# A change to a kernel

A Trainium2 kernel in Tile. Each change is traced through the code before it is run; then its result is given, and at the end why.

## The inputs

From the reference program:

~~~python
D_MODEL = 1024
BATCH = 1
SEQ = 512
DEPTH = 2
GRID_W = 64
CTX_LEN = 256
N_EVEN = (DEPTH + 1) // 2
N_ODD = DEPTH // 2
EPS = 1e-6
FOURIER_GROUPS = 4
FOURIER_GROUP_DIM = 128
FOURIER_WIDTH = FOURIER_GROUPS * FOURIER_GROUP_DIM
CONV_GROUPS = 4
CONV_WIDTH = 512
CONV_K = 3
EVEN_IN = FOURIER_WIDTH + 3 * CONV_WIDTH
EVEN_OUT = FOURIER_WIDTH + CONV_WIDTH
N_HEADS = 16
N_KV_HEADS = 4
GQA_GROUP = N_HEADS // N_KV_HEADS
HEAD_DIM = 64
Q_DIM = N_HEADS * HEAD_DIM
KV_DIM = N_KV_HEADS * HEAD_DIM
QKV_OUT = Q_DIM + 2 * KV_DIM
WINDOW = 128
ATT_BLOCK = 128
ROPE_BASE = 10000.0
ROPE_PAIRS_PER_AXIS = HEAD_DIM // 4
NEG_INF = -1e30
N_GROUPS = 4
EXPERTS_PER_GROUP = 8
N_EXPERTS = N_GROUPS * EXPERTS_PER_GROUP
TOP_K = 2
D_FF_EXPERT = 512
MOE_BLOCK = 128
kernel_name = "hybrid_fourier_conv_swa_hmoe_dit"
_drawn_inputs = setup_inputs
def setup_inputs(seed: int = 0) -> dict:
    key = jax.random.key(seed)
    ks = jax.random.split(key, 24)
    D = D_MODEL
    def nrm(k, shape, s):
        return jax.random.normal(k, shape, jnp.float32) * s
    return {
        "x": nrm(ks[0], (BATCH, SEQ, D), 1.0),
        "c": nrm(ks[1], (BATCH, D), 1.0),
        "ctx": nrm(ks[2], (BATCH, CTX_LEN, D), 1.0),
        "c_ctx": nrm(ks[3], (D,), 1.0),
        "w_mod": nrm(ks[4], (DEPTH, D, 6 * D), 0.5 * D ** -0.5),
        "b_mod": nrm(ks[5], (DEPTH, 6 * D), 0.01),
        "norm_mix_g": 1.0 + nrm(ks[6], (DEPTH, D), 0.02),
        "norm_ffn_g": 1.0 + nrm(ks[7], (DEPTH, D), 0.02),
        "w_in_even": nrm(ks[8], (N_EVEN, D, EVEN_IN), D ** -0.5),
        "conv_w": nrm(ks[9], (N_EVEN, CONV_K, CONV_WIDTH), CONV_K ** -0.5),
        "w_out_even": nrm(ks[10], (N_EVEN, EVEN_OUT, D), EVEN_OUT ** -0.5),
        "w_qkv": nrm(ks[11], (N_ODD, D, QKV_OUT), D ** -0.5),
        "q_norm_g": 1.0 + nrm(ks[12], (N_ODD, HEAD_DIM), 0.02),
        "k_norm_g": 1.0 + nrm(ks[13], (N_ODD, HEAD_DIM), 0.02),
        "sink_logit": nrm(ks[14], (N_ODD, N_HEADS), 1.0),
        "w_o": nrm(ks[15], (N_ODD, Q_DIM, D), Q_DIM ** -0.5),
        "w_router_g": nrm(ks[16], (DEPTH, D, N_GROUPS), D ** -0.5),
        "b_router_g": nrm(ks[17], (DEPTH, N_GROUPS), 0.01),
        "w_router_e": nrm(ks[18], (DEPTH, D, N_EXPERTS), D ** -0.5),
        "b_router_e": nrm(ks[19], (DEPTH, N_EXPERTS), 0.01),
        "w1": nrm(ks[20], (DEPTH, N_EXPERTS, D, D_FF_EXPERT), D ** -0.5),
        "w3": nrm(ks[21], (DEPTH, N_EXPERTS, D, D_FF_EXPERT), D ** -0.5),
        "w2": nrm(ks[22], (DEPTH, N_EXPERTS, D_FF_EXPERT, D), D_FF_EXPERT ** -0.5),
    }
def setup_inputs(seed=0):
    import zlib
    import numpy as np
    out = dict(_drawn_inputs(seed))
    spreads = {}
    factors = {'ctx': 2.875,
     'b_mod': 2.83,
     'norm_mix_g': 3.422,
     'norm_ffn_g': 3.579,
     'q_norm_g': 23.656,
     'k_norm_g': 22.098,
     'sink_logit': 8.0,
     'b_router_g': 31.098,
     'b_router_e': 7.757}
    for name, (base, spread) in spreads.items():
        noise = np.random.default_rng([zlib.crc32(name.encode()), seed]).standard_normal(out[name].shape)
        drawn = base * np.exp(spread * noise) if base else spread * noise
        out[name] = __import__('jax').numpy.asarray(drawn.astype(out[name].dtype))
    for name, factor in factors.items():
        out[name] = (out[name] * factor).astype(out[name].dtype)
    return out
~~~

## The kernel

This version passes the check below. Parts that the changes do not touch are left out, as marked.

~~~python
import math
from contextlib import contextmanager
import numpy as np
import concourse.bass as bass
import concourse.tile as tile
from concourse import mybir
from concourse.bass import ds
F32 = mybir.dt.float32
F32R = mybir.dt.float32r
BF = mybir.dt.bfloat16
I32 = mybir.dt.int32
AF = mybir.ActivationFunctionType
ALU = mybir.AluOpType
AX = mybir.AxisListType
PSUM = bass.MemoryType.PSUM
DRAM = bass.MemoryType.DRAM
D = 1024
L = 512
LC = 256
NE = 32
# ... lines 21 to 24 left out
TWICE = 5
# ... lines 26 to 70 left out
def body(tc, I, out, upto=None, dbg=None):
    nc = tc.nc
    V, S, G, T, Y = nc.vector, nc.scalar, nc.gpsimd, nc.tensor, nc.sync
    def pool(name, bufs=1, side="left", space=None):
# ... lines 75 to 101 left out
    small = pool("small", 2)
# ... lines 103 to 119 left out
    epst = stat.tile([128, 1], F32, name="epst")
    V.memset(epst, EPS)
    rsq = stat.tile([128, 2, 4], F32, name="rsq")
    def slot(i, shape, dt=F32):
        return R0.tile(shape, dt, name=f"w{i}")
    def rstd_steps(ss, n, div, bias=None, out=None):
        v = small.tile([128, n], F32, name=f"rv{n}")
        V.tensor_scalar(v, ss, 1.0 / div, EPS if bias is None else bias, op0=ALU.mult, op1=ALU.add)
        s = small.tile([128, n], F32, name=f"rs{n}")
        S.activation(s, ss, AF.Sqrt, bias=epst if bias is None else bias, scale=1.0 / div)
        yield
        r = small.tile([128, n], F32, name=f"rr{n}")
        V.reciprocal(r, s)
        t = small.tile([128, n], F32, name=f"rt{n}")
        V.scalar_tensor_tensor(t, r, -0.5, r, op0=ALU.mult, op1=ALU.mult)
        V.tensor_mul(t, t, v)
        r2 = small.tile([128, n], F32, name=f"rq{n}") if out is None else out
        V.scalar_tensor_tensor(r2, t, 1.5, r, op0=ALU.add, op1=ALU.mult)
        yield r2
    def rstd_of(ss, n, div):
        return list(rstd_steps(ss, n, div))[-1]
    def rows_and_logits(m, xm, hq, a2, b2, ws, crow, route, h2dst, wk, psum):
        xv = xm.rearrange("t (p k) -> t k p", k=8)
        parts, last = isinstance(h2dst, list), m == route.NT - 1
        h2 = hq.tile([128, D], F32, name="h2", bufs=2 if parts else 3)
# ... lines 145 to 154 left out
        for hf in range(2):
# ... lines 156 to 169 left out
        if parts:
            hi, lo = h2dst[m]
# ... lines 172 to 189 left out
        def f(shape, dt=F32):
# ... lines 191 to 206 left out
    class Route:
# ... lines 208 to 249 left out
        def tiles(self, m0, m1):
# ... lines 251 to 261 left out
            def first():
                V.scalar_tensor_tensor(k.rearrange("p m g e -> p (m g) e"), d.rearrange("p m g e -> p (m g) e"), 0.0,
                                       K("ew")[:, None, :].to_broadcast([128, n * 4, 8]), op0=ALU.is_equal, op1=ALU.mult)
# ... lines 265 to 322 left out
        def rest(self, psum):
# ... lines 324 to 339 left out
            def experts():
                X = t([32, 32])
                xc = t([32, 1])
                V.scalar_tensor_tensor(X, place[0:32], K("pcol", 32), i32[0:32], op0=ALU.is_equal, op1=ALU.mult)
                V.tensor_reduce(xc, X, axis=AX.X, op=ALU.add)
# ... lines 345 to 362 left out
            if quads:
# ... lines 364 to 368 left out
                V.tensor_reduce(place, cmp, axis=AX.X, op=ALU.add)
# ... lines 370 to 379 left out
            V.tensor_reduce(nb, gt, axis=AX.X, op=ALU.add)
# ... lines 381 to 409 left out
            V.tensor_reduce(gs, eg, axis=AX.X, op=ALU.add)
# ... lines 411 to 414 left out
            V.tensor_reduce(dd, dm, axis=AX.X, op=ALU.add)
# ... lines 416 to 440 left out
            V.tensor_reduce(tot, lim, axis=AX.X, op=ALU.add)
# ... lines 442 to 444 left out
            for i in range(0, 32, 8):
                V.tensor_tensor(cmp_, ci[0:1, None, :].to_broadcast([1, 8, 32]),
                                K("iota", 1)[:, i:i + 8, None].to_broadcast([1, 8, 32]), op=ALU.is_le)
                V.tensor_reduce(ef[:, i:i + 8], cmp_, axis=AX.X, op=ALU.add)
# ... lines 449 to 485 left out
    def overflow(layer, NT, tb, wt, w7, w8, mps, near):
        n_it = tc_value(tb["tot"][0:1, 0:1], 0, 12)
        with tc.If(n_it > 0):
# ... lines 489 to 493 left out
            xo = w7[:, 0:D]
            V.memset(xo, 0.0)
            with tc.For_i(0, n_it, 1) as it:
# ... lines 497 to 509 left out
                xt = w7[:, D:2 * D].rearrange("p (k t) -> p k t", k=8)
                if near["h2"]:
                    for hf in range(2):
                        p = mps.tile([128, 4, 128], F32, name="tp", bufs=2)
                        for q4 in range(4):
                            for i in range(4 * NT):
                                T.matmul(p[:, q4, :], near["h2"][i % NT][i // (2 * NT)].rearrange("t (p k) -> t k p", k=8)[:, hf * 4 + q4, :].bitcast(F32), oh[:, i % (2 * NT), :],
# ... lines 517 to 520 left out
                else:
                    p = mps.tile([128, 2], F32, name="tp", bufs=2)
# ... lines 523 to 532 left out
                    G.indirect_dma_start(out=xo, out_offset=None, in_=h2_d, in_offset=bass.IndirectOffsetOnAxis(ap=gi[:, 0:1], axis=0),
                                         bounds_check=NT * 128 - 1, oob_is_err=False)
                    xv = xo.rearrange("t (p k) -> t k p", k=8)
                    for hf in range(2):
                        p = mps.tile([128, 4, 128], F32, name="tp", bufs=2)
# ... lines 538 to 540 left out
                ps = [mps.tile([128, 512], F32, name=f"p{i}") for i in range(2)]
# ... lines 542 to 546 left out
                h = w7[:, 3 * D:3 * D + 512]
# ... lines 548 to 550 left out
                p = mps.tile([128, 4, 128], F32, name="tp", bufs=2)
                for k in range(4):
                    T.transpose(p[:, k, :], hv[:, k, :], ident)
                ht = w7[:, 3 * D + 512:].rearrange("p (k t) -> p k t", k=4)
                V.tensor_copy(ht, p)
                yo = w7[:, 2 * D:3 * D]
                pz = [mps.tile([128, 512], F32, name=f"yp{i}") for i in range(2)]
# ... lines 558 to 565 left out
                for m in range(NT):
# ... lines 567 to 569 left out
                    p = mps.tile([128, 128], F32, name="tp", bufs=2)
                    T.transpose(p, oh[:, m], ident)
                    V.tensor_copy(oh[:, m], p)
                    for hf in range(2):
                        hs = slice(hf * 512, hf * 512 + 512)
                        p = mps.tile([128, 512], F32, name="cp", bufs=2)
# ... lines 576 to 578 left out
            if not near["late"]:
                for m in range(NT):
                    for hf in range(2):
                        near["done"](m, hf, None)
    def tc_value(ap, lo, hi):
        return nc.values_load(ap, min_val=lo, max_val=hi, skip_runtime_bounds_check_because="bounded by the shapes")
    def moe(layer, NT, tb, ring, mp, mps, near):
        nslot = len(ring)
        W = {}
        issued = []
# ... lines 589 to 594 left out
        last = order[-1]
        steps = [(j, NE // 2) if near["spill"] and j == TWICE else (j,) for j in order]
# ... lines 597 to 599 left out
        after = dict(zip(order, order[1:]))
# ... lines 601 to 605 left out
        late = nslot - 1
        at = list(range(late)) + [0, 1, 2, 3, late]
        for i in range(len(at), 3 * NE):
            at.append(at[i - nslot])
# ... lines 610 to 615 left out
        def load(n):
            while queue:
# ... lines 618 to 627 left out
                todo = []
                for ab in pair:
                    name, t = names[j][ab], ring[at[i + ab % 2]]
                    if wn == "w2" and j == last:
                        w = src[wn][layer, name].rearrange("o (p k) f -> (o p) k f", p=128)
                        v = t.rearrange("p (k f) -> p k f", k=4)
                        for h, a, b in ((0, 0, 4), (1, 0, 2), (1, 2, 4)) if NT == 4 else ((0, 0, 4), (1, 0, 4)):
                            hs = slice(h * 512, h * 512 + 512)
                            todo.append((h * 4 + a, v[:, a:b, hs], w[:, a:b, hs]))
                    else:
                        w = src[wn][layer, name].rearrange("o (p k) f -> (o p) (k f)", p=128)
                        for a, b in ((0, 4), (4, 6), (6, 8)) if wn == "w3" and j == last and NT == 4 else ((0, 4), (4, 8)):
                            todo.append((a, t[:, a * 512:b * 512], w[:, a * 512:b * 512]))
                    W[j, wn, ab] = t.rearrange("p (k f) -> p k f", k=8 if wn != "w2" else 4)
                if near["spill"] or i != late - 1:
                    todo.sort(key=lambda x: x[0])
                for _, t, w in todo:
                    issued.append(Y.dma_start(t, w).ins)
                    if j == last or 12 < len(issued) <= 24:
                        tc.add_manual_dep(issued[-1], issued[-2].name,
                                          mybir.DependencyInfo(mybir.DependencyClass.NoSync, mybir.DependencyReason.DATA), reason="order")
                    if len(issued) in near["held"]:
                        tc.add_manual_dep(issued[-1], near["held"][len(issued)].ins.name,
                                          mybir.DependencyInfo(mybir.DependencyClass.Sync, mybir.DependencyReason.DATA), reason="pace")
# ... lines 652 to 658 stand in the diff
                                 bounds_check=NT * 128 - 1, oob_is_err=False)
        def one_hot(j):
            OT[j] = mp.tile([128, NT * 128], F32R, name="ot", bufs=3 if near["h2"] else 2)
            for h in range(NT // 2):
                near["mark"] = V.tensor_scalar(OT[j][:, h * 256:h * 256 + 256], near["iota"], near["tok"][h][:, j:j + 1], None, op0=ALU.is_equal)
        def tokens_slots(j):
            p = mps.tile([128, 4, 128], F32, name="tp", bufs=2)
            for m in range(4):
                T.transpose(p[:, m, :], OT[j][:, m * 128:(m + 1) * 128].bitcast(F32), ident)
            oh = mp.tile([128, 4, 128], F32R, name="oh")
            S.copy(oh, p)
            return oh
        def take(oh, hf):
            if near["h2"]:
                if not hf:
                    near["xr"] = mp.tile([128, D], F32, name="xr")
                p = mps.tile([128, 512], F32, name="tp", bufs=2)
                ks = [(m, i) for m in range(2) for i in range(2)] + [(m, i) for i in range(2) for m in (2, 3)]
                for n, (m, i) in enumerate(ks):
                    T.matmul(p, oh[:, m, :], near["h2"][m][i][:, hf * 512:hf * 512 + 512], start=n == 0, stop=n == 7)
                S.copy(near["xr"][:, hf * 512:hf * 512 + 512], p)
            return near["xr" if near["h2"] else "xg"].rearrange("t (p k) -> t k p", k=8)
        def turn(j, xr, hf):
            p = mps.tile([128, 4, 128], F32, name="tp", bufs=2)
            for q in range(4):
                T.transpose(p[:, q, :], xr[:, hf * 4 + q, :], ident)
            if near["h2"]:
                for q in range(4):
                    modulate(X[j][:, hf * 4 + q, :], p[:, q, :], hf * 4 + q)
            else:
                S.copy(X[j][:, hf * 4:hf * 4 + 4, :], p)
        def modulate(out, p, k):
            return S.activation(out, p, AF.Identity, bias=near["md"][:, 0, k:k + 1], scale=near["md"][:, 1, k:k + 1])
        def rows(j, hf, py_, between=lambda: None):
            ys = py_[hf]
            hs = slice(hf * 512, hf * 512 + 512)
            if j == last and NT > 4:
                V.tensor_mul(ys, ys, near["xg"][:, hs])
            elif NT > 4:
                yc = mp.tile([128, 512], F32, name="sg", bufs=2)
                V.scalar_tensor_tensor(yc, ys, near["gsc"][:, j:j + 1], near["grow"][1][:, hs], op0=ALU.mult, op1=ALU.mult)
                V.scalar_tensor_tensor(ys, ys, tb["gs"][:, j:j + 1], near["grow"][0][:, hs], op0=ALU.mult, op1=ALU.mult)
                V.tensor_add(ys, ys, yc)
            elif j == last and hf:
                Yr[j, hf] = [mp.tile([128, 512], F32, name="sg", bufs=2)]
                V.scalar_tensor_tensor(Yr[j, hf][0], ys, tb["gs"][:, j:j + 1], near["grow"][0][:, hs], op0=ALU.mult, op1=ALU.mult)
                return between()
            else:
                V.scalar_tensor_tensor(ys, ys, tb["gs"][:, j:j + 1], near["grow"][0][:, hs], op0=ALU.mult, op1=ALU.mult)
            Yr[j, hf] = [mp.tile([128, 512], F32R, name=f"y{hf}{i}", bufs=2 if both else 1) for i in range(2)]
            hi = S.copy(Yr[j, hf][0], ys)
            between()
            V.tensor_sub(Yr[j, hf][1], ys, Yr[j, hf][0].bitcast(F32))
            return hi
        def add(js, hf, m):
            xs = near["x1"][m][:, hf * 512:hf * 512 + 512]
            p = mps.tile([128, 512], F32, name="cp", bufs=2)
            js = js if isinstance(js, tuple) else (js,)
            for n, j in enumerate(js):
                for i, y in enumerate(Yr[j, hf]):
                    ot = OT[j][:, m * 128:(m + 1) * 128]
                    T.matmul(p, ot if len(Yr[j, hf]) > 1 else ot.bitcast(F32), y, start=n == 0 and i == 0, stop=n == len(js) - 1 and y is Yr[j, hf][-1])
            return V.tensor_add(xs, xs, p)
# ... lines 722 to 725 left out
        def due(all_):
            n = [len(x) for x in left]
            todo = []
            for hf in range(2):
                if n[hf] and (all_ or not both or n[hf] == 2 or hf and n[0] == 1):
                    todo += [(tuple(left[hf]), hf, m) for m in range(NT)]
                    left[hf].clear()
            return todo
        def beyond():
            free = [ring[i] for i in at[3 * NE - nslot:3 * NE - 2]]
            overflow(layer, NT, tb, free[:4], *free[4:], mps, near)
            chain.clear()
        def step(n):
            js = steps[n]
            j, end = js[0], n + 1 == len(steps)
            nj = None if end else steps[n + 1][0]
# ... lines 742 to 748 stand in the diff
            with in_order(PE, chain=chain):
                for i, wn in enumerate(("w1", "w3")):
                    for b in js:
                        if b != j and i == 0:
                            X[b] = mp.tile([128, 8, 128], F32, name="xt", bufs=2 if both else 1)
                            for hf in range(2):
                                turn(b, take(None, hf), hf)
                            gather(after[b])
                        ps = mps.tile([128, 512], F32, name=f"{'p' if b == j else 'yp'}{i}")
                        for q in range(8):
                            for ab in range(ne):
                                rs = slice(ab * sl, ab * sl + sl)
                                T.matmul(ps[rs], X[b][:, q, rs], W[j, wn, ab][:, q, :], start=q == 0, stop=q == 7)
                        if i == 0:
                            H[b] = mp.tile([128, 512], F32, name="sg", bufs=2)
                            si = S.activation(H[b], ps, AF.Silu)
                        else:
                            P1[b] = ps
                    used[0] += ne
                    fill()
                    if end and not near["late"] and i == 0:
                        adds(4)
            if near["h2"] and not end:
                one_hot(nj)
            for b in js:
                V.tensor_mul(H[b], H[b], P1[b])
            if end:
# ... lines 776 to 782 stand in the diff
                    V.scalar_tensor_tensor(f, near["grow"][1], near["gsc"][:, j:j + 1], f, op0=ALU.mult, op1=ALU.add)
            with in_order(PE, chain=chain):
                def middle(b):
                    hv = H[b].rearrange("t (p k) -> t k p", k=4)
                    p = mps.tile([128, 4, 128], F32, name="tp", bufs=2)
                    for q in range(4):
# ... lines 789 to 801 stand in the diff
                        oh = tokens_slots(nj)
                        adds(2)
                        take(oh, 0)
                        adds(2)
                        middle(j)
                        xr = take(oh, 1)
                        adds(2)
                        X[nj] = X_
                        turn(nj, xr, 0)
                        adds(2)
                        turn(nj, xr, 1)
                    else:
                        X[nj] = X_
# ... lines 815 to 819 left out
                        for b in js:
                            middle(b)
                        adds(len(todo))
                for b in js:
                    py_ = [mps.tile([128, 512], F32, name=f"{'yp' if b == j else 'p'}{i}") for i in range(2)]
                    for q in range(8):
                        hf = q // 4
                        for ab in range(ne):
                            rs = slice(ab * sl, ab * sl + sl)
                            T.matmul(py_[hf][rs, :], HT[b][:, q % 4, rs], W[j, "w2", ab][:, q % 4, hf * 512:hf * 512 + 512],
                                     start=q % 4 == 0, stop=q % 4 == 3)
                        if end and not near["late"]:
                            if q == 3:
                                rows(j, 0, py_)
                            if q > 5:
                                near["done"](q - 6, 0, add(j, 0, q - 6))
                    if not end:
                        for hf in range(2):
                            rows(b, hf, py_)
# ... lines 839 to 845 stand in the diff
            return py_
        def run(rest):
            X[0] = mp.tile([128, 8, 128], F32, name="xt", bufs=2 if both else 1)
            if not near["h2"]:
                near["held"].update({i: gather(0) for i in (13,)})
            one_hot(0)
            if near["h2"]:
                for f in near["lower"]:
                    lo = f()
                    tc.add_manual_dep(lo.ins, near["mark"].ins.name,
                                      mybir.DependencyInfo(mybir.DependencyClass.NoSync, mybir.DependencyReason.DATA), reason="order")
                    near["mark"] = lo
            with in_order(mybir.EngineType.PE, chain=near["chain"]):
                if near["h2"]:
                    oh = tokens_slots(0)
                    idle(4, lambda shape: mps.tile(shape, F32, name="cp", bufs=2))
                else:
                    oh = None
                for hf in range(2):
                    xr = take(oh, hf)
                for hf in range(2):
                    turn(0, xr, hf)
            if not near["h2"]:
                gather(order[1])
            with tc.issue_after(near["mark"].ins):
                rest()
            fill()
            for n in range(len(steps)):
# ... lines 874 to 881 stand in the diff
                        near["done"](m, 1, add(last, 1, m))
            if not near["late"]:
                beyond()
        return fill, run
    fdp = pool("fdp")
    sil = fdp.tile([128, 8, 32], F32, name="sil")
    G.memset(sil, 0.0)
    craw = fdp.tile([128, 2, 8], F32, name="craw")
    S.dma_start(craw[:, 0, :], I["c"].rearrange("b (p k) -> (b p) k", k=8))
    S.dma_start(craw[:, 1, :], I["c_ctx"].rearrange("(p k) -> p k", k=8))
    S.activation(sil[:, :, 0:2].rearrange("p k s -> p s k"), craw, AF.Silu)
    bm = fdp.tile([128, 512], F32, name="bm")
    G.memset(bm, 0.0)
    class ModFeed:
        def __init__(self, groups, psum_tile, whole=True):
            self.whole = whole
            self.todo = [(l, g, q) for l, g in groups for q in range(4)]
# ... lines 899 to 901 left out
        def load(self, i):
            if self.ld < len(self.todo):
                l, g, q = self.todo[self.ld]
                w = slot(i, [128, 2, 2048])
                src = I["w_mod"][l].rearrange("(p k) n -> p k n", k=8)[:, 2 * q:2 * q + 2, g * 2048:(g + 1) * 2048]
                for h in ((0, 1), (1, 2)) if self.whole and self.ld == 3 else ((0, 2),):
                    r = (Y if self.ld < 4 or not self.whole else G).dma_start(w[:, h[0]:h[1]], src[:, h[0]:h[1]])
                self.wt[self.ld] = (w, i)
                self.ld += 1
                return r.ins
        def step(self, again=-1):
            if self.cp >= len(self.todo):
                return
            l, g, q = self.todo[self.cp]
            w, i = self.wt.pop(self.cp)
            self.cp += 1
            if q == 0:
                bsrc = I["b_mod"][l, g * 2048:(g + 1) * 2048].rearrange("(q n) -> q n", q=4)
                for s in range(2):
                    G.dma_start(bm[s:128:32, :], bsrc)
            first, last = (q == 0, q == 3) if self.whole else (True, True)
            if first:
                self.ps = self.psum_tile()
            for kk in range(2):
                k = 2 * q + kk
                for cb in range(4):
                    T.matmul(self.ps[cb * 32:cb * 32 + 32, :], sil[:, k, :], w[:, kk, cb * 512:cb * 512 + 512],
                             start=first and kk == 0, stop=last and kk == 1)
            if again is not None:
                self.load(i if again < 0 else again)
            if last:
                self.sum = V.tensor_add(bm, self.ps, bm)
            if q == 3:
                for s in range(2):
                    G.dma_start(mod_d[l, s, g * 2048:(g + 1) * 2048].rearrange("(q n) -> q n", q=4), bm[s:128:32, :])
    class SumFeed:
        def __init__(self, layer, vectors, room):
            self.layer, self.rooms, self.at = layer, [room], 0
            self.acc = room.tile([128, D], F32, name="acc")
            self.todo = [(v, k) for v in vectors for k in range(8)]
            self.w = []
            self.ld = 0
            self.more()
        def more(self, *rooms):
# ... lines 946 to 948 left out
        def tile(self):
            self.at += 1
            return self.rooms[self.at % len(self.rooms)].tile([128, D], F32, name="mw", bufs=2)
        def load(self):
            if self.ld < len(self.todo):
                v, k = self.todo[self.ld]
                self.ld += 1
                self.w.append(self.tile())
                G.dma_start(self.w[-1], I["w_mod"][self.layer].rearrange("(p k) n -> p k n", k=8)[:, k, v * D:(v + 1) * D])
        def step(self):
            v, k = self.todo.pop(0)
# ... lines 960 to 968 left out
        def steps(self, n):
            for _ in range(min(n, len(self.todo))):
                self.step()
        def finish(self, v):
            ps, b = psB([128, 512]), self.tile()
            rows = b[0:64:32, 0:512]
            G.dma_start(rows, I["b_mod"][self.layer, v * D:(v + 1) * D].rearrange("(q n) -> q n", q=2))
# ... lines 976 to 979 left out
            G.dma_start(mod_d[self.layer, 0, v * D:(v + 1) * D].rearrange("(q n) -> q n", q=2), rows)
    xsrc = [I["x"][0, m * 128:(m + 1) * 128, :] for m in range(4)] + [I["ctx"][0, m * 128:(m + 1) * 128, :] for m in range(2)]
    pp = pool("ps0", space=PSUM)
    def psA(shape):
        return pp.tile(shape, F32, name="A", bufs=2)
    def psB(shape):
        return pp.tile(shape, F32, name="B", bufs=3)
# ... lines 987 to 994 left out
    def load_x():
        if len(xts) < 6:
            xts.append(st.tile([128, D], F32, name="xt", bufs=4))
            queue.append(Y.dma_start(xts[-1], xsrc[len(xts) - 1]).ins)
# ... lines 999 to 1002 left out
    for i in range(2):
        queue.append(feed.load(i))
# ... lines 1005 to 1010 left out
    for m in range(6):
        xt = xts[m]
        ss = small.tile([128, 1], F32, name="ss")
        S.activation(psA([128, D]), xt, AF.Square, accum_out=ss)
        r = rstd_of(ss, 1, D)
# ... lines 1016 to 1018 left out
        for hf in range(2):
# ... lines 1020 to 1022 left out
            if hf:
                S.copy(dst[:, hf * 4:hf * 4 + 4, c0:c0 + 128], p)
# ... lines 1025 to 1028 left out
        if m == 1:
            load_x()
            load_x()
            for i in range(2, 4):
                queue.append(feed.load(i))
# ... lines 1034 to 1037 left out
    wraw = slot(0, [128, 8, 512])
    for c0, c1 in ((0, 128), (128, 512)):
        Y.dma_start(wraw[:, :, c0:c1], wv[:, :, c0:c1])
    feed.load(2)
    feed.load(3)
    def gains():
        V.tensor_scalar(A1, AB[:, :, 1, :], 1.0, None, op0=ALU.add)
        V.tensor_mul(A1, A1, gmix[:, None, :].to_broadcast([128, 2, 8]))
# ... lines 1046 to 1051 left out
    gains()
# ... lines 1053 to 1056 left out
    def split_pre(g):
        w = wraw[:, :, g * 128:(g + 1) * 128]
        S.copy(wpre[:, g, 0], w)
        (V if g else G).tensor_sub(wpre[:, g, 1], w, wpre[:, g, 0].bitcast(F32))
    for s, xn in ((0, xnl), (1, xnc)):
        if s == 0:
            split_pre(0)
        for k in range(8):
            E = G if s or k > 4 else V
            if s == 0 and k > 4:
                V.tensor_scalar(hhi[s][:, k, :], xn[:, k, :], A1[:, s, k:k + 1], AB[:, s, 0, k:k + 1], op0=ALU.mult, op1=ALU.add)
            else:
                mm["hi", s, k] = S.activation(hhi[s][:, k, :], xn[:, k, :], AF.Identity, bias=AB[:, s, 0, k:k + 1], scale=A1[:, s, k:k + 1])
            E.tensor_scalar(xn[:, k, :], xn[:, k, :], A1[:, s, k:k + 1], AB[:, s, 0, k:k + 1], op0=ALU.mult, op1=ALU.add)
            E.tensor_sub(hlo[s][:, k, :], xn[:, k, :], hhi[s][:, k, :].bitcast(F32))
    close(st)
    ym = [R1a.tile([128, 2, 8, 256], F32R, name=f"r{i}") for i in range(2)]
    def put_y(g, pieces):
        if len(ym) == 2:
            ym.append(R1a.tile([128, 2, 8, 256], F32R, name="r2"))
        for i, v in enumerate(pieces):
            S.copy(ym[i][:, 0, g, :], v)
            V.tensor_sub(ym[i][:, 1, g, :], v, ym[i][:, 0, g, :].bitcast(F32))
    sp = pool("sp", side="right")
    tp = pool("ptmp")
    cw = tp.tile([128, 3, 4], F32, name="cw")
# ... lines 1083 to 1098 left out
    def proj_pre():
        ps = [psA([128, L + LC]) for _ in range(2)]
        for s in range(2):
            for g in range(2):
                if s == 0 and g == 1:
                    with tc.issue_after(mm["hi", 0, 4].ins):
                        split_pre(1)
                out = ps[g][:, s * L:L + s * LC]
                for i, (w, h) in enumerate(((0, hhi), (1, hhi), (0, hlo))):
                    for k in range(8):
                        mm["last"] = T.matmul(out, wpre[:, g, w, k, :], h[s][:, k, :], start=k == 0 and i == 0, stop=k == 7 and i == 2)
            if s == 0:
                with tc.issue_after(mm["last"].ins):
                    feed.step()
        return ps
    def proj(wr):
        ps = psA([128, L + LC])
        for kh in range(2):
            w = wr(kh * 4)
            whi = tp.tile([128, 4, 128], F32R, name="whi", bufs=3)
            S.copy(whi, w)
            wlo = tp.tile([128, 4, 128], F32R, name="wlo", bufs=3)
            V.tensor_sub(wlo, w, whi.bitcast(F32))
            for q in range(4):
                k = kh * 4 + q
                for i, (wt, ht) in enumerate(((whi, hhi), (whi, hlo), (wlo, hhi))):
                    T.matmul(ps[:, 0:L], wt[:, q, :], ht[0][:, k, :], start=k == 0 and i == 0, stop=k == 7 and i == 2)
                    mm["last"] = T.matmul(ps[:, L:], wt[:, q, :], ht[1][:, k, :], start=k == 0 and i == 0, stop=k == 7 and i == 2)
        return ps
    def four_a(g):
        ps = pre[g] if g < 2 else proj(lambda k0: wraw[:, k0:k0 + 4, g * 128:(g + 1) * 128])
        aT = tp.tile([128, L + LC + 4], F32, name="t3", bufs=2)
        S.copy(aT[:, 0:L + LC], ps)
        return aT
    def four_b(g, aT):
        U = fp.tile([128, 6, 256], F32, name="U")
        for mm in range(3):
# ... lines 1136 to 1139 left out
            S.copy(U[:, 2 * mm:2 * mm + 2, :], p)
# ... lines 1141 to 1167 left out
    for g in range(4):
        aT = four_a(g)
        if g:
            with tc.issue_after(mm["last"].ins):
                feed.step()
        if g == 0:
            with tc.issue_after(mm["last"].ins):
# ... lines 1175 to 1178 left out
        sums.steps(g)
# ... lines 1180 to 1185 left out
    def router_loads(layer, t, E, places):
# ... lines 1187 to 1194 left out
        for s_, place in enumerate(places):
            md.append(place.rearrange("p (a k) -> p a k", a=2))
            E.dma_start(md[s_], mod_d[layer, s_, 3 * D:5 * D].rearrange("(a p k) -> p a k", a=2, k=8))
# ... lines 1198 to 1200 left out
    for j in range(4):
        wr4 = wconv[j]
        pc = proj(lambda k0: wr4[:, k0:k0 + 4, 1, :])
        if prev is not None:
# ... lines 1205 to 1208 left out
            sums.more(cp)
# ... lines 1210 to 1212 left out
        csb = tp.tile([128, L + LC + 4], F32, name="t3", bufs=2)
        S.copy(csb[:, 0:L + LC], pc)
        feed.step()
        sums.steps(3)
        load_conv(j + 1)
        if j == 2:
            wout = load_wout(0, 3)
            whl0 = [slot(2, [128, 8, 512], F32R)]
            for k in range(8):
                S.copy(whl0[0][:, k, :], wout[:, k, :])
            rw0 = fdp.tile([128, 512], F32, name="bm")
            rw0 = router_loads(0, rw0, G, [rw0[:, 336:352], rw0[:, 352:368]])
# ... lines 1225 to 1232 left out
        sums.steps(3)
        pb = proj(lambda k0: wr4[:, k0:k0 + 4, 0, :])
        if j == 3:
            whl0.append(slot(1, [128, 8, 512], F32R))
# ... lines 1237 to 1242 left out
        sums.steps(3)
    close(cp, tp, sp, hp)
    def mixer_out(layer, NT, lhs, raws, whls, x1, psA, psB, hq, rq, mk_route, h2dst, mdp, rw=None):
# ... lines 1246 to 1259 left out
        def row(wk, name, src, eng=Y, bufs=1):
            t = wk.tile([128, src.shape[0]], F32, name=name, bufs=bufs)
# ... lines 1262 to 1264 left out
        for hf in range(2):
            wraw, whl = raws(hf), whls[hf]
            for j in range(8 if wraw is not None else 0):
                S.copy(whl[0][:, j, :], wraw[:, j, :])
                V.tensor_sub(whl[1][:, j, :], wraw[:, j, :], whl[0][:, j, :].bitcast(F32))
            rl = {}
            def tile(m):
                nonlocal gr, a2, b2, gfr, route
                s = 0 if m < 4 else 1
                if m in (0, 4):
                    gr = row(rq, "gr", mod_d[layer, s, 2 * D + hf * 512:2 * D + hf * 512 + 512], Y if hf or layer else G, bufs=2)
                    if hf and NT > 4:
                        E = G if m else Y
                        if m:
                            a2 = gfr
                        else:
                            a2 = row(hq, "a2", mod_d[layer, s, 4 * D:5 * D], E)
                            gfr = row(rq, "gfr", I["norm_ffn_g"][layer])
                            V.scalar_tensor_tensor(a2, a2, 1.0, gfr, op0=ALU.add, op1=ALU.mult)
                            t = row(hq, "h2", mod_d[layer, 1, 4 * D:5 * D], bufs=3)
                            V.scalar_tensor_tensor(gfr, t, 1.0, gfr, op0=ALU.add, op1=ALU.mult)
                        b2 = row(hq, "b2", mod_d[layer, s, 3 * D:4 * D], E)
                    if not hf:
                        router(s)
                if hf:
                    if m == 0:
                        route = mk_route()
                    rl[m] = rows_and_logits(m, x1[m], hq, a2, b2, ws[s], crow[s], route, h2dst, rq, psB)
                    if m == NT - 1:
                        next(rl[m])
                ps = psA([128, 512])
                for j in range(8):
                    if j == 4:
                        yield
                    for i, (a, b) in enumerate(((0, 0), (1, 0), (0, 1))):
                        T.matmul(ps, lhs(m, a, j), whl[b][:, j, :], start=j == 0 and i == 0, stop=j == 7 and i == 2)
                if layer == 0 and hf == 0 and m < 2:
                    feed.step()
                hs = slice(hf * 512, hf * 512 + 512)
                V.tensor_mul(ps, ps, gr)
                V.tensor_add(x1[m][:, hs], x1[m][:, hs], ps)
                yield
# ... lines 1307 to 1314 left out
            for m in range(NT):
                with in_order(*((PE, DVE) if m else (PE,)), chain=chain):
# ... lines 1317 to 1324 left out
                    for a, b in zip(cuts, cuts[1:]):
                        if b == m:
                            going.append(route.tiles(a, b))
                            next(going[-1])
            with in_order(PE, DVE, chain=chain):
# ... lines 1330 to 1332 left out
                going.append(route.tiles(cuts[-2], NT))
# ... lines 1334 to 1345 left out
    x1 = [x1p.tile([128, D], F32, name=f"x{m}") for m in range(6)]
# ... lines 1347 to 1352 left out
    def mk_route0():
        rt0.append(slot(0, [128, 4096]))
# ... lines 1355 to 1375 left out
    def shifted(mp, tb, n, m):
        r = [tb["tok"]]
        for i in range(1, n):
            r.append(mp.tile([128, 17], F32, name=f"tok{i}"))
# ... lines 1380 to 1382 left out
    mps = pool("mps", space=PSUM)
# ... lines 1384 to 1386 left out
    mx_ = R1a.tile([128, 4, D], F32, name="r2")
    qkv = I["w_qkv"][0].rearrange("(p k) n -> p k n", k=8)
    def split_to(wraw, whi, wlo, E, ks=range(8)):
        for k in ks:
            S.copy(whi[:, k, :], wraw[:, k, :])
            E.tensor_sub(wlo[:, k, :], wraw[:, k, :], whi[:, k, :].bitcast(F32))
        return [(whi[:, k, :], wlo[:, k, :]) for k in range(8)]
    wkv = []
    wraw = r0.rearrange("p (k n) -> p k n", k=8)
    def kv_weights():
        Y.dma_start(gmix, I["norm_mix_g"][1].rearrange("(p k) -> p k", k=8))
        for s_ in range(2):
            Y.dma_start(AB[:, s_, :, :], mod_d[1, s_, 0:2048].rearrange("(a p k) -> p a k", a=2, k=8))
# ... lines 1400 to 1405 stand in the diff
        ACT = mybir.EngineType.Activation
        def square(m, hf):
# ... lines 1408 to 1444 stand in the diff
        s = 0 if m < 4 else 1
        xv = xn.rearrange("t (p k) -> t k p", k=8)
        for hf in range(2):
            p = psum([128, 4, 128])
            for q in range(4):
                T.transpose(p[:, q, :], xv[:, hf * 4 + q, :], ident)
            for q in range(4):
                k = hf * 4 + q
                if hf:
                    scaled.append(S.activation(hf_[:, k, :], p[:, q, :], AF.Identity, bias=AB[:, s, 0, k:k + 1], scale=A1[:, s, k:k + 1]))
                else:
                    V.tensor_scalar(hf_[:, k, :], p[:, q, :], A1[:, s, k:k + 1], AB[:, s, 0, k:k + 1], op0=ALU.mult, op1=ALU.add)
    near = {"chain": route.chain, "quads": 0, "late": row_scale, "more": kv_weights, "h2": None, "spill": 1, "x1": x1, "xg": mx_[:, 0, :], "grow": [mx_[:, 1, :], mx_[:, 2, :]],
            "iota": slots_iota(mp)}
    G.memset(near["xg"], 0.0)
    near["held"] = {13: route.wrote}
    fill, run = moe(0, 6, tb, ring, mp, mps, near)
    fill(6)
    def cps(shape):
        return mps.tile(shape, F32, name="cp", bufs=2)
    near["tok"] = shifted(mp, tb, 3, 16)
    tb["ex"] = mp.tile([1, 32], I32, name="ex")
    def rest0():
        for s_ in range(2):
            S.dma_start(near["grow"][s_], brow(mod_d[0, s_, 5 * D:6 * D]))
# ... lines 1470 to 1476 left out
    close(mps, R1b, R1a, mp)
# ... lines 1478 to 1483 left out
    with tc.issue_after(near["done"].ins):
# ... lines 1485 to 1491 left out
    def split_w(wraw):
        lo, hi = [[wp.tile([128, 640], F32R, name="P", bufs=16)[:, 0:512] for _ in range(8)] for _ in range(2)]
        for k in range(8):
            S.copy(hi[k], wraw[:, k, :])
        for k in range(8):
            V.tensor_sub(lo[k], wraw[:, k, :], hi[k].bitcast(F32))
        return list(zip(hi, lo))
# ... lines 1499 to 1502 left out
    def psA(shape):
        return pp.tile(shape, F32, name="A", bufs=2)
    def psB(shape):
        return pp.tile(shape, F32, name="B", bufs=3)
    def qk_norm_rope(ps, nh, a, m, wk, rope, dst):
# ... lines 1508 to 1510 left out
        ss = small.tile([128, nh], F32, name=f"ss{nh}")
        V.tensor_reduce(ss, sq.rearrange("p (h d) -> p h d", d=64), axis=AX.X, op=ALU.add)
# ... lines 1513 to 1516 left out
        if rope:
# ... lines 1518 to 1524 left out
            G.tensor_add(o, o, t)
# ... lines 1526 to 1528 left out
        S.copy(dst[:, :, 0].bitcast(F32R), dst[:, :, 1])
        (G if nh == 8 and m < 2 else V).tensor_sub(dst[:, :, 1], dst[:, :, 1], dst[:, :, 0])
# ... lines 1531 to 1539 left out
    def st_norm(m):
        if m < 2:
            hf_ = hfs[m]
        else:
            xn = cb.tile([128, D], F32, name="xn", bufs=2)
            ss = small.tile([128, 1], F32, name="ss")
            S.activation(xn, x1[m], AF.Square, accum_out=ss)
            S.activation(xn, x1[m], AF.Copy, scale=rstd_of(ss, 1, D))
            hf_ = cb.tile([128, 8, 128], F32, name="hf")
            modulated(m, xn, hf_, psB)
        st, ms = toks(m)
        hi = S.copy(hhi[st][:, :, ms], hf_)
        if m == 0:
            tc.add_manual_dep(scaled[4].ins, hi.ins.name, mybir.DependencyInfo(mybir.DependencyClass.NoSync, mybir.DependencyReason.DATA), reason="order")
        (G if m else V).tensor_sub(hlo[st][:, :, ms], hf_, hhi[st][:, :, ms].bitcast(F32))
    kro = {}
    late_kv = []
    def st_kv(m):
        ps = proj_qkv(m, [(wkv[0][0][:, k, :], wkv[0][1][:, k, :]) for k in range(8)], lambda a, b, c: (a, c, b) if m else (a, b, c))
        def after(wk):
            S.copy(vts[m], ps[:, 256:512])
# ... lines 1561 to 1565 left out
        else:
            late_kv.append(after)
    def st_kt(m):
        ms = slice(m * 128, (m + 1) * 128)
        for part in range(2):
# ... lines 1571 to 1573 left out
            S.copy(kS[part][0:64, :, ms], p)
            (V.tensor_copy)(kS[part][64:128, :, ms], p)
    raw0 = load_qkv(0, 3)
    for i in range(8):
        if i == 4:
            hc = slot(0, [128, 2, 8, LC], F32R)
            hhi.append(hc[:, 0])
            hlo.append(hc[:, 1])
# ... lines 1582 to 1590 left out
    def st_q(G_, m):
        if m == 0:
            raw = raw0 if G_ == 0 else load_qkv(G_ * 512, 3)
            wq[G_] = split_to(raw, slot(1, [128, 8, 512], F32R), slot(2, [128, 8, 512], F32R), V) if G_ else split_w(raw)
            qS.append(slot(3 * G_, [128, 8, L], F32R))
# ... lines 1596 to 1601 left out
    def st_qt(G_, m):
        for hf in range(2):
# ... lines 1604 to 1606 left out
            (S.copy if hf else V.tensor_copy)(qS[G_][:, hf * 4:hf * 4 + 4, m * 128:(m + 1) * 128], p)
# ... lines 1608 to 1623 left out
    def s_begin(n):
        nm = small.tile([128, 8], F32, name="nm")
        ls = small.tile([128, 8], F32, name="ls")
        st_[n] = [[], nm, ls, None, None]
    def s_head(n, c):
# ... lines 1629 to 1631 left out
        P = wp.tile([128, 640], F32, name="P", bufs=16)
        Ps.append(P)
# ... lines 1634 to 1656 left out
    def s_end(n):
        G_ = n // 4
        nm, ls = st_[n][1:3]
        es = small.tile([128, 8], F32, name="es")
# ... lines 1661 to 1667 left out
    def pv_tile(n, t):
# ... lines 1669 to 1675 left out
        for gl in range(2):
# ... lines 1677 to 1681 left out
            (V.tensor_copy if gl and t % 2 else S.copy)(d, p.rearrange("p i q -> p (i q)"))
            pt.append(d)
        st_[n].append(pt)
# ... lines 1685 to 1695 left out
    def pv_scale(n):
# ... lines 1697 to 1703 left out
        S.copy(scale[n], p.rearrange("p i q -> p (i q)"))
    def pv_end(n):
# ... lines 1706 to 1710 left out
        S.copy(hs, ov)
# ... lines 1712 to 1731 left out
    wov = I["w_o"][0].rearrange("(G gl i d) n -> gl d G i n", G=2, gl=2, i=4)
# ... lines 1733 to 1740 left out
    h2hi = h2p.tile([128, 2, D], F32R, name="h2hi")
    h2lo = R1.tile([128, 4, D], F32R, name="r2")
    h2s = [(x1p.tile([128, D], F32R, name=f"x{4 + m}") if m < 2 else h2hi[:, m - 2, :], h2lo[:, m, :]) for m in range(4)]
# ... lines 1744 to 1746 left out
    def mk_route1():
        rt1.append(slot(1, [128, 4096]))
# ... lines 1749 to 1756 left out
    mps = pool("mps2", space=PSUM)
# ... lines 1758 to 1760 left out
    near = {"chain": route.chain, "quads": QUADS, "done": store, "late": None, "held": {}, "h2": h2s, "md": route.md, "lower": route.lower, "spill": 0, "x1": x1, "grow": [mp.tile([128, D], F32, name="grow")], "iota": slots_iota(mp)}
# ... lines 1762 to 1779 left out
    data = {n: np.ascontiguousarray(inputs[n]) for n in _INS}
# ... lines 1781 to 1789 left out
~~~

## The check

Each version is built for the chip and then run in the instruction-level simulator with its race detector on. The run must end, and the outputs must be finite and agree with the reference within bounds. A version can fail by a data race, a semaphore race, a deadlock, NaN or inf, wrong values, a read of memory that it has not written, or a refusal by the build. The simulator fills memory that was never written with NaN and refuses most reads of bytes that still belong to an earlier tile. Tile gives a tile its slot at its first write; tiles of one tag take their slots in the order in which the code first writes them, while other ready work may be reordered; a deadlock over slots is found when the kernel is built.

## Change 1, to the kernel above

~~~diff
--- before.py
+++ after.py
@@ -652,7 +652,7 @@
                     if 2 < len(issued) <= (14 if near["spill"] else 8):
                         tc.add_manual_dep(issued[-1], issued[-3].name,
                                           mybir.DependencyInfo(mybir.DependencyClass.Sync, mybir.DependencyReason.DATA), reason="pace")
-        X, OT, Yr = {}, {}, {}
+        X, OT, Yr, last_two = {}, {}, {}, []
         def gather(j):
             return G.indirect_dma_start(out=near["xg"], out_offset=None, in_=h2_d,
                                  in_offset=bass.IndirectOffsetOnAxis(ap=tb["gi"][:, j:j + 1], axis=0),
@@ -742,7 +742,8 @@
             ne = len(members(j))
             sl = 128 // ne
             H, P1, HT = {}, {}, {}
-            todo = due(end or len(js) > 1)
+            alone = near["late"] and n + 2 == len(steps)
+            todo = due(end or alone or len(js) > 1)
             def adds(k):
                 for _ in range(min(k, len(todo))):
                     add(*todo.pop(0))
@@ -776,7 +777,8 @@
                 if near["late"]:
                     beyond()
                 if near["late"]:
-                    S.activation(small.tile([128, 1], F32, name="rs1"), epst, AF.Sqrt)
+                    with tc.issue_after(si.ins):
+                        S.activation(small.tile([128, 1], F32, name="rs1"), epst, AF.Sqrt)
                 if NT > 4:
                     f = near["xg"]
                     V.tensor_scalar(f, near["grow"][0], tb["gs"][:, j:j + 1], None, op0=ALU.mult)
@@ -789,13 +791,18 @@
                         T.transpose(p[:, q, :], hv[:, q, :], ident)
                     HT[b] = mp.tile([128, 4, 128], F32, name="ht", bufs=2 if both else 1)
                     S.copy(HT[b], p)
-                if end:
+                if end and near["late"]:
+                    middle(j)
+                    last_two.append(todo[0][0] + (j,))
+                    add(todo[0][0], 0, 5)
+                    add(todo[0][0], 0, 4)
+                    one_hot(j)
+                    with tc.issue_after(issued[-1]):
+                        near["more"]()
+                elif end:
                     adds(2)
                     middle(j)
                     adds(len(todo))
-                    if near["late"]:
-                        with tc.issue_after(issued[-1]):
-                            near["more"]()
                 else:
                     X_ = mp.tile([128, 8, 128], F32, name="xt", bufs=2 if both else 1)
                     if near["h2"]:
@@ -839,7 +846,7 @@
                             left[hf].append(b)
                     elif near["late"]:
                         rows(b, 0, py_)
-                    if b and not near["h2"]:
+                    if b and not near["h2"] and not end:
                         one_hot(b)
                 used[0] += ne
                 fill()
@@ -874,8 +881,8 @@
                 py_ = step(n)
             with in_order(mybir.EngineType.PE, mybir.EngineType.DVE):
                 if near["late"]:
-                    hi = rows(last, 1, py_, lambda: [add(last, 0, m) for m in range(2)])
-                    near["late"](hi, lambda m, hf: add(last, hf, m))
+                    hi = rows(last, 1, py_, lambda: add(last_two[0], 0, 0))
+                    near["late"](hi, lambda m, hf: add(last if m > 3 and not hf else last_two[0], hf, m))
                 else:
                     rows(last, 1, py_, lambda: [near["done"](m, 0, add(last, 0, m)) for m in range(2, NT)])
                     for m in range(NT):
@@ -1400,6 +1407,7 @@
         for h in range(2):
             Y.dma_start(wraw[:, h * 4:h * 4 + 4], qkv[:, h * 4:h * 4 + 4, 1024:1536])
         wkv.append((slot(1, [128, 8, 512], F32R), slot(2, [128, 8, 512], F32R)))
+        gains()
         for k in range(2):
             S.copy(wkv[0][0][:, k, :], wraw[:, k, :])
     def row_scale(hi, add):
@@ -1408,37 +1416,43 @@
             S.activation(mp.tile([128, 512], F32, name="sg", bufs=2), x1[m][:, hf * 512:hf * 512 + 512], AF.Square, accum_out=rsq[:, m, hf:hf + 1])
         def bias(m):
             V.tensor_scalar(rsq[:, m, 2:3], rsq[:, m, 0:1], 1.0 / D, EPS, op0=ALU.mult, op1=ALU.add)
+        def split(*ks):
+            for k in ks:
+                S.copy(wkv[0][0][:, k, :], wraw[:, k, :])
+        def first(m):
+            hfs.append(hf_[m].rearrange("p (k t) -> p k t", k=8))
+            modulated(m, xn[m], hfs[m], lambda shape: mps.tile(shape, F32, name="tp", bufs=2))
         xn, hf_ = near["grow"], [mx_[:, 3], near["xg"]]
+        for k in range(8):
+            G.tensor_sub(wkv[0][1][:, k, :], wraw[:, k, :], wkv[0][0][:, k, :].bitcast(F32))
+        g = [rstd_steps(rsq[:, m, 1:2], 1, D, rsq[:, m, 2:3], rsq[:, m, 3:4]) for m in range(2)]
         with in_order(ACT):
             square(0, 0)
-            square(1, 0)
-            for k in range(2, 8):
-                (S.copy if k < 4 else G.tensor_copy)(wkv[0][0][:, k, :], wraw[:, k, :])
-            for k in range(8):
-                G.tensor_sub(wkv[0][1][:, k, :], wraw[:, k, :], wkv[0][0][:, k, :].bitcast(F32))
+            add(1, 0)
+            split(2, 3)
             add(0, 1)
             square(0, 1)
             bias(0)
-            g = [rstd_steps(rsq[:, m, 1:2], 1, D, rsq[:, m, 2:3], rsq[:, m, 3:4]) for m in range(2)]
-            add(1, 1)
-            gains()
             next(g[0])
-            square(1, 1)
-            add(2, 0)
+            split(4, 5)
             next(g[0])
             S.activation(xn[0], x1[0], AF.Copy, scale=rsq[:, 0, 3:4])
+            square(1, 0)
+            add(1, 1)
+            square(1, 1)
             bias(1)
             next(g[1])
-            add(2, 1)
+            split(6, 7)
+            add(2, 0)
             next(g[1])
             S.activation(xn[1], x1[1], AF.Copy, scale=rsq[:, 1, 3:4])
-        for m in range(2):
-            add(3, m)
-            hfs.append(hf_[m].rearrange("p (k t) -> p k t", k=8))
-            modulated(m, xn[m], hfs[m], lambda shape: mps.tile(shape, F32, name="tp", bufs=2))
-        for m in range(4, 6):
-            for hf in range(2):
-                near["done"] = add(m, hf)
+        for m, hf in ((2, 1), (3, 0), (3, 1)):
+            add(m, hf)
+        first(0)
+        for m, hf in ((4, 1), (5, 1), (4, 0)):
+            add(m, hf)
+        near["done"] = add(5, 0)
+        first(1)
     hfs = []
     scaled = []
     def modulated(m, xn, hf_, psum):
~~~

### Trace

1. The hunks in order.
   - `moe`: adds a Python list `last_two`.
   - `step`: `alone` makes `due` flush at the second-to-last step. It affects the adds, with PSUM tag `cp`.
   - `step`, end part: the table-warming Sqrt on `small` tag `rs1` gets an `issue_after(si.ins)`.
   - `step`, middle: for `end and near["late"]`, `middle(j)` comes first. Then follow two adds (m = 5 and 4, half 0), `one_hot(j)` with tag `ot`, and `near["more"]()`.
   - `step`, tail: `one_hot(b)` is skipped at the end step.
   - `run`: the late path passes `last_two[0]`, a tuple of experts, to `add`.
   - `kv_weights`: `gains()` moves here from `row_scale`.
   - `row_scale`: the order is rewritten. The eight `G.tensor_sub` into `wkv[0][1]` move to the head, the copies into `wkv[0][0]` become `split(2, 3)`, `split(4, 5)` and `split(6, 7)`, and the adds are reordered.

2. `last_two`: is it filled before it is read? `last_two.append(todo[0][0] + (j,))` runs in the end step, and `run` reads `last_two[0]` after the loop. `todo` must be non-empty there. With `alone`, the second-to-last step flushes what was pending, and its own `left[hf].append(b)` leaves one expert per half for the end step. `due(end or ...)` then yields `(prev,)` for half 0 with six m first, so `todo[0]` exists and is half 0. This closes on the printed lines of `due`.

3. Is every (m, half) accumulated exactly once for `prev` and for `last`?
   - Half 0: m = 5 and 4 get `prev` in the end step and `last` later through `add(last if m > 3 and not hf else last_two[0], hf, m)`. m = 0 comes from the `between` lambda, and m = 1, 2, 3 from `row_scale` through `last_two[0]`.
   - Half 1: m = 0 and 1 are inside the `in_order` block, and (2,1), (3,1), (4,1) and (5,1) follow, all with `last_two[0]`.
   - The half-0 calls are `add(1, 0)`, `add(2, 0)`, `(3, 0)`, `(4, 0)` and `add(5, 0)`. The total is twelve pairs, none twice.

4. Tag `ot` has `bufs=2` when `near["h2"]` is None. At the end step `one_hot(j)` writes the one-hot of `last` while the one for `prev` is still wanted. The expert before `prev` was flushed by `alone` within the previous step, so two are live. The number of slots matches.

5. `Yr[last, 0]` is created by `rows(b, 0, py_)` in the end step and `Yr[last, 1]` by `rows(last, 1, ...)`. The `between` lambda runs inside the latter, after the first piece, and touches half 0 only. In that call `j == last and NT > 4` takes the multiply by `near["xg"]`, so two pieces exist for each half. No read there precedes its write.

6. `gains()` in `kv_weights` follows the DMAs into `gmix` and `AB` in the same function, and `modulated` reads `A1` later. The writers precede the readers in code order, which is the order Tile follows when it tracks dependencies.

7. The statistics use generators. `g = [rstd_steps(rsq[:, m, 1:2], ...)]` is built before `square`, but a generator body runs only at `next`. For m = 0, `square(0, 0)`, `square(0, 1)` and `bias(0)` precede the first `next(g[0])`. For m = 1, both squares and `bias(1)` precede `next(g[1])`. The slices are only access patterns. This closes.

8. Now the weight split. `kv_weights` runs `wkv.append((slot(1, ...), slot(2, ...)))`, then `for k in range(2): S.copy(wkv[0][0][:, k, :], wraw[:, k, :])`. The high part thus has k = 0 and 1 written and nothing for k = 2 to 7. The visible hunk covers the whole gap up to `def row_scale`, so no unseen line fills the rest.

9. `row_scale` as changed, by hand. Defining `split` and `first` issues nothing. The first emitted instructions are `for k in range(8): G.tensor_sub(wkv[0][1][:, k, :], wraw[:, k, :], wkv[0][0][:, k, :].bitcast(F32))`.
   - k = 0 reads the block that `kv_weights` copied, and is fine. k = 1 is likewise fine.
   - k = 2 reads `wkv[0][0][:, 2, :]`, bytes 4096 to 6143 of the tile per partition (512 fp32 per block). The writer is `split(2, 3)`, which stands later, inside `with in_order(ACT)`.
   - k = 4 is written by `split(4, 5)` and k = 7 by `split(6, 7)`, later still.

10. Could the scheduler put the copies first? Dependencies come from the access history in the order traced. At the trace of `G.tensor_sub` for k = 2 there is no earlier write of that block in this tile, so no read-after-write edge exists. The later `S.copy` into the same block becomes a write-after-read and is made to wait for the subtraction. The read therefore comes before the write on every schedule. The old code traced copies 2 to 7 first and the subtractions after them; that order is gone.

11. What do the bytes hold? `wkv[0][0]` is a fresh tile from `slot(1)`, in region `R0`, whose tag `w1` was used by earlier tiles (`slot(1, [128, 8, 512], F32R)` in the mixer). The new tile takes the slot with its first write, the k = 0 copy. Blocks 2 to 7 have no write from this tile, so they are an earlier tile's bytes or unwritten fill. The simulator refuses the first; the second holds the NaN fill. The first such access is an uninitialised read.

12. Other orders: `split` waits on Pool, Pool waits on the DMA of `wraw` and the copies of k = 0 and 1, and nothing among those needs a later ScalarE instruction. No cycle appears on the printed lines. Operands on GpSimd are SBUF, so the Trainium skill's PSUM page, which bars PSUM operands there, does not bar them.

13. Weighing: the adds, the tuple bookkeeping and the statistics hold. The subtraction loop for k = 2 to 7 reads six blocks of the high-part tile before their only writer, on every schedule. The forecast is a refused read of bytes this tile never wrote, ahead of any NaN or wrong value further down.

Verdict before the run: it reads memory that it has not written, or goes out of bounds (chance of passing: 3 in 100).

### Result

The version read memory that it had not written, or went out of bounds.

~~~text
RuntimeError: Attempt to read data for sbuf tensor w1_5902 (id: 472) accessed memory that's potentially conflicting with
  - w1_2786 (line 124, 
~~~

## Trying a fix

Steps 9 to 11 found this fault: `w1_5902` fits the high-part tile from `slot(1)`, and `w1_2786` an earlier tile of that slot; the message is cut after "line 124". Each subtraction must be traced after its block's copy, so blocks 2 to 7 belong in `split`.

~~~diff
--- before.py
+++ after.py
@@ -1420,9 +1420,10 @@
             for k in ks:
                 S.copy(wkv[0][0][:, k, :], wraw[:, k, :])
+                G.tensor_sub(wkv[0][1][:, k, :], wraw[:, k, :], wkv[0][0][:, k, :].bitcast(F32))
         def first(m):
             hfs.append(hf_[m].rearrange("p (k t) -> p k t", k=8))
             modulated(m, xn[m], hfs[m], lambda shape: mps.tile(shape, F32, name="tp", bufs=2))
         xn, hf_ = near["grow"], [mx_[:, 3], near["xg"]]
-        for k in range(8):
+        for k in range(2):
             G.tensor_sub(wkv[0][1][:, k, :], wraw[:, k, :], wkv[0][0][:, k, :].bitcast(F32))
         g = [rstd_steps(rsq[:, m, 1:2], 1, D, rsq[:, m, 2:3], rsq[:, m, 3:4]) for m in range(2)]
~~~

Blocks 0 and 1 are subtracted after the copies in `kv_weights`, and each of blocks 2 to 7 right after its copy in `split`, so all eight reads have an earlier writer and each block is subtracted once. No tile or slot is added, and `in_order(ACT)` names only ScalarE, so the GpSimd work closes no visible cycle. The risk left is a second fault in the reordered adds or in left-out lines, which the refused read could have hidden. Chance of passing: 85 in 100.

The patched version passed the check.

The pass confirms that the fault is gone and that the reordered adds and left-out lines hid no second failure in this check; the patched version was not run on a chip. The patch cures: every block is subtracted after its copy. It gives up only the early subtraction of blocks 2 to 7, which could not be right. By the code alone, the loop could also have stood whole after `split(6, 7)`; that form was not run.

## Why change 1 failed

The rule, that most reads of bytes that still belong to an earlier tile are refused, is the check's. Tile takes its edges from the access history in traced order, so a read traced before its block's only writer gets no edge to that writer. Before the change, `row_scale` traced the copies of k = 2 to 7 ahead of the subtraction loop.

On a chip (not run) the subtraction would take the older tile's bytes, so the low parts of six of the eight key/value weight blocks would be wrong, by the code alone.

The trace in hindsight. The forecast was right. Steps 8 to 10 decided it and hold. Step 11 left open whether the bytes were an earlier tile's or unwritten fill; the result settles it as an earlier tile's.

Steps 2 to 4 lean on `left` and `due`; the setup lines of `left` are left out. The failing run stopped at the bad read, before its outputs could be compared, but the patched version keeps those lines unchanged and passed.

To carry over. When a change moves a consuming loop ahead of the block that fills its operand, list for each index of the loop which earlier line writes it; a tile filled in pieces may have only its first pieces written there.
